# A change to a kernel

A Trainium2 kernel in Tile for eight cores. Each change is traced through the code before it is run; then its result is given, and at the end why.

## The inputs

From the reference program:

~~~python
D_MODEL = 1024
BATCH = 1
SEQ = 512
DEPTH = 2
HEAD_DIM = 64
BLK = 128
NEG = -1e30
RMS_EPS = 1e-6
FOX_HEADS = 8
DIL_HEADS = 8
DIL_BRANCHES = ((128, 1), (512, 4), (2048, 16))
MLA_HEADS = 8
MLA_Q_RANK = 384
MLA_KV_RANK = 256
MLA_NOPE = 64
MLA_ROPE = 32
MLA_V = 64
ROPE_THETA = 10000.0
SWA_Q_HEADS = 8
SWA_KV_HEADS = 2
SWA_WINDOW = 128
N_GROUPS = 4
EXPERTS_PER_GROUP = 8
N_EXPERTS = N_GROUPS * EXPERTS_PER_GROUP
EXPERT_TOPK = 2
D_EXPERT = 256
EVEN_SPLIT = [FOX_HEADS * HEAD_DIM] * 3 + [FOX_HEADS] + [DIL_HEADS * HEAD_DIM] * 3
EVEN_IN = sum(EVEN_SPLIT)
EVEN_MIX = (FOX_HEADS + DIL_HEADS) * HEAD_DIM
ODD_SPLIT = [MLA_Q_RANK, MLA_KV_RANK, MLA_ROPE, SWA_Q_HEADS * HEAD_DIM, SWA_KV_HEADS * HEAD_DIM, SWA_KV_HEADS * HEAD_DIM]
ODD_IN = sum(ODD_SPLIT)
ODD_MIX = MLA_HEADS * MLA_V + SWA_Q_HEADS * HEAD_DIM
N_EVEN = (DEPTH + 1) // 2
N_ODD = DEPTH // 2
kernel_name = "hybrid_fox_dilated_mla_swa_hmoe"
F32 = jnp.float32
~~~

The reference program's inputs, by name, type and shape, before any split over the cores:

~~~text
x: bfloat16 [1, 512, 1024]
attn_norm: bfloat16 [2, 1024]
ffn_norm: bfloat16 [2, 1024]
final_norm: bfloat16 [1024]
e_w_in: bfloat16 [1, 1024, 3080]
e_b_f: bfloat16 [1, 8]
e_w_out: bfloat16 [1, 1024, 1024]
o_w_in: bfloat16 [1, 1024, 1440]
o_q_norm: bfloat16 [1, 384]
o_kv_norm: bfloat16 [1, 256]
o_w_uq: bfloat16 [1, 384, 768]
o_w_ukv: bfloat16 [1, 256, 1024]
o_sinks: bfloat16 [1, 8]
o_w_out: bfloat16 [1, 1024, 1024]
moe_w_group: bfloat16 [2, 1024, 4]
moe_b_group: bfloat16 [2, 4]
moe_w_router: bfloat16 [2, 1024, 32]
moe_b_router: bfloat16 [2, 32]
moe_w_gate: bfloat16 [2, 4, 8, 1024, 256]
moe_w_up: bfloat16 [2, 4, 8, 1024, 256]
moe_w_down: bfloat16 [2, 4, 8, 256, 1024]
~~~

## The kernel

This version passes the check below. Parts that the changes do not touch are left out, as marked.

~~~python
import numpy as np
import ml_dtypes
import concourse.bass as bass
from concourse import mybir
BF = mybir.dt.bfloat16
HF = mybir.dt.float16
F32 = mybir.dt.float32
U32 = mybir.dt.uint32
ACTF = mybir.ActivationFunctionType
ALU = mybir.AluOpType
AX = mybir.AxisListType
ALL8 = ("core_a", "core_b", "hbm")
GROUPS = [list(range(8))]
P = 128
CAP = 64
NEG = -1e30
EPS = 1e-6
QSC = 96.0 ** -0.5
def input_shard_spec():
    return {
        "e_b_f": (None, ALL8),
        "o_sinks": (None, ALL8),
        "o_w_uq": (None, None, ALL8),
        "o_w_ukv": (None, None, ALL8),
        "moe_w_gate": (None, ("core_a", "core_b"), "hbm", None, None),
        "moe_w_up": (None, ("core_a", "core_b"), "hbm", None, None),
        "moe_w_down": (None, ("core_a", "core_b"), "hbm", None, None),
    }
# ... lines 29 to 65 left out
def _rope():
    inv = 10000.0 ** (-np.arange(0, 32, 2, dtype=np.float64) / 32)
    ang = np.arange(512)[:, None] * inv[None, :]
    return np.cos(ang), np.sin(ang)
def _f32_tables():
# ... lines 71 to 81 left out
    for n, a in cols.items():
        off[n] = (c, a.shape[1])
        c += a.shape[1]
        parts.append(np.asarray(a, np.float32))
    return np.concatenate(parts, 1).astype(np.float32), off
def _slope_rows():
    t = np.arange(512)
    r = np.zeros((8, 3, 512), np.float32)
    for h in range(8):
        s = 2.0 ** -(h + 1)
        r[h, 0] = s * (t // 256) * 256
        r[h, 1] = s * (t % 256)
    return r.astype(np.float16)
def kernel(tc, ins, outs):
    nc = tc.nc
# ... lines 97 to 106 left out
    pos_np = (2.0 ** -(np.arange(8) + 1))[:, None, None] * (np.arange(4)[None, None, :] * P + np.arange(P)[None, :, None])
    idb_d = nc.inline_tensor(np.eye(P).astype(ml_dtypes.bfloat16), name="identbt")
    pos_d = nc.inline_tensor(pos_np.astype(np.float32), name="slopepos")
    x = ins["x"]
    from contextlib import ExitStack
    with ExitStack() as st:
        cp = st.enter_context(tc.sbuf_pool(name="cp", bufs=1))
        wp = st.enter_context(tc.sbuf_pool(name="wp", bufs=1))
        bp = st.enter_context(tc.sbuf_pool(name="bp", bufs=3))
        ap = st.enter_context(tc.sbuf_pool(name="ap", bufs=1))
        kp = st.enter_context(tc.sbuf_pool(name="kp", bufs=2))
        sp = st.enter_context(tc.sbuf_pool(name="sp", bufs=2))
        pp = st.enter_context(tc.psum_pool(name="pp", bufs=7))
        wmp = st.enter_context(tc.psum_pool(name="wmp", bufs=1))
        ET = mybir.EngineType
        st.enter_context(tc.manual_schedule(engines={ET.SP, ET.PE}))
        def ps(shape, dt=F32, name="ps"):
            return pp.tile(shape, dt, name=name, tag="ps")
        def warm(n, rhs, w=None):
            wt = wmp.tile([P, 512], F32, name="warm", tag="warm")
            for _ in range(n):
                nc.tensor.matmul(wt[:], lhsT=(w or identh)[:], rhs=rhs, start=True, stop=True)
        gate_n = [0]
        def sp_gate(src):
            d = nc.dram_tensor("gate%d" % gate_n[0], [1, 1], src.dtype)
            gate_n[0] += 1
            nc.sync.dma_start(out=d[:, :], in_=src)
        def big(shape, dt, name):
            return bp.tile(shape, dt, name=name, tag="big")
        pre = cp.tile([P, 8], F32, name="pre")
        nc.vector.memset(pre[:], 0.0)
        nc.scalar.activation(pre[:, 4:8], pre[:, 0:4], ACTF.Exp)
        xt = big([P, 4, 1024], BF, "xt")
        for i in range(4):
            nc.sync.dma_start(out=xt[:, i, :], in_=x[0, i * P:(i + 1) * P, :])
        identb = cp.tile([P, P], BF, name="identb")
        nc.scalar.dma_start(out=identb[:], in_=idb_d[:, :])
        g0b = cp.tile([P, 8], BF, name="g0b")
        nc.scalar.dma_start(out=g0b[:], in_=ins["attn_norm"][0].rearrange("(k p) -> p k", p=P))
        g0 = cp.tile([P, 8], F32, name="g0")
        nc.gpsimd.tensor_copy(g0[:], g0b[:])
        identh = cp.tile([P, P], HF, name="identh")
        nc.gpsimd.tensor_copy(identh[:], identb[:])
        onesf = cp.tile([P, P], F32, name="onesf")
        nc.gpsimd.memset(onesf[:], 1.0)
        w0 = wp.tile([P, 8, 385], BF, name="w0", tag="w0")
        win = ins["e_w_in"][0]
        bfb = cp.tile([P, 1], BF, name="bfb")
        cb = cp.tile([P, cb_np.shape[1]], BF, name="cb")
        for c, base in ((6, 1536), (0, 0), (1, 1544), (2, 512), (3, 2056), (None, 0), (4, 1024), (5, 2568)):
            if c is None:
                nc.sync.dma_start(out=bfb[:], in_=ins["e_b_f"][0].partition_broadcast(P))
                nc.sync.dma_start(out=cb[:], in_=cb_d[:, :])
                continue
            if c == 6:
                src = win[:, bass.ds(pid + base, 1)]
                dst = w0[:, :, 384:385]
            else:
                src = win[:, bass.ds(pid * 64 + base, 64)]
                dst = w0[:, :, c * 64:(c + 1) * 64]
            nc.sync.dma_start(out=dst, in_=src.rearrange("(k p) c -> p k c", p=P))
        cf = cp.tile([P, cf_np.shape[1]], F32, name="cf")
        def C(n, a=0, b=None):
            o, w = cbo[n]
            return cb[:, o + a:o + (w if b is None else b)]
        def CF(n):
            o, w = cfo[n]
            return cf[:, o:o + w]
        ident = C("ident")
        xo = ap.tile([P, 512], BF, name="xo")
        for h in range(2):
            nc.sync.dma_start(out=xo[h * 64:(h + 1) * 64, :], in_=x[0, bass.ds(pid * 64, 64), h * 512:(h + 1) * 512])
        qa = [ap.tile([P, 512], HF, name="qa%d" % h) for h in range(2)]
        ka = [ap.tile([P, 512], HF, name="ka%d" % h) for h in range(2)]
        nc.vector.memset(qa[0][64:67, :], 16.0)
        nc.vector.memset(qa[1][64:67, :], 1.0)
        nc.sync.dma_start(out=ka[1][64:67, :], in_=slope_d[bass.ds(pid, 1), :, :].rearrange("a r t -> (a r) t"))
        wo_t = [wp.tile([P, 8, 1024], BF, name="wo%d" % l, tag="wo") for l in range(1)]
        def load_wo(wt, src):
            for hh in range(2):
                for half in range(2):
                    nc.sync.dma_start(
                        out=wt[half * 64:(half + 1) * 64, :, hh * 512:(hh + 1) * 512],
                        in_=src[half * 512:(half + 1) * 512, hh * 512:(hh + 1) * 512].rearrange("(r p) d -> p r d", p=64))
        load_wo(wo_t[0], ins["e_w_out"][0])
        def moe_small(l):
            wr_b = cp.tile([P, 8, 40], BF, name="wrb%d" % l)
            nc.gpsimd.memset(wr_b[:, :, 4:8], 0.0)
            nc.sync.dma_start(out=wr_b[:, :, 0:4], in_=ins["moe_w_group"][l].rearrange("(k p) c -> p k c", p=P))
            nc.sync.dma_start(out=wr_b[:, :, 8:40], in_=ins["moe_w_router"][l].rearrange("(k p) c -> p k c", p=P))
            gf = cp.tile([P, 8], BF, name="gf%d" % l)
            nc.sync.dma_start(out=gf[:], in_=ins["ffn_norm"][l].rearrange("(k p) -> p k", p=P))
            wr = cp.tile([P, 8, 40], F32, name="wr%d" % l)
            nc.gpsimd.tensor_tensor(out=wr[:], in0=wr_b[:], in1=gf[:].unsqueeze(2).to_broadcast([P, 8, 40]), op=ALU.mult)
            bb = cp.tile([64, 40], BF, name="bb%d" % l)
            nc.gpsimd.memset(bb[:, 4:8], -3e38)
            nc.sync.dma_start(out=bb[:, 0:4], in_=ins["moe_b_group"][l].partition_broadcast(64))
            nc.sync.dma_start(out=bb[:, 8:40], in_=ins["moe_b_router"][l].partition_broadcast(64))
            gf32 = cp.tile([P, 8], F32, name="gff%d" % l)
            nc.gpsimd.tensor_copy(gf32[:], gf[:])
            return wr, bb, gf32
        def gbc(src, name):
            g = cp.tile([P, 512], BF, name=name)
            for h in range(2):
                nc.sync.dma_start(out=g[h * 64:(h + 1) * 64, :], in_=src[h * 512:(h + 1) * 512].partition_broadcast(64))
            return g
        def expert_loads(l):
            res, up, down = [], [], []
            for e in range(4):
                t = [wp.tile([P, 8, 256], BF, name="wg%d_%d" % (l, e), tag="wg%d" % e),
                     wp.tile([P, 8, 256], BF, name="wu%d_%d" % (l, e), tag="wu%d" % e),
                     wp.tile([P, 2, 1024], BF, name="wd%d_%d" % (l, e), tag="wd%d" % e)]
                res.append(t)
                for n, dst, lst in (("moe_w_gate", t[0], up), ("moe_w_up", t[1], up), ("moe_w_down", t[2], down)):
                    lst.append(lambda n=n, dst=dst, e=e: nc.sync.dma_start(out=dst[:], in_=ins[n][l, 0, e].rearrange("(k p) f -> p k f", p=P)))
            return res, up, down
        ms = [moe_small(0)]
        nc.sync.dma_start(out=cf[:], in_=cf_d[:, :])
        iou = cp.tile([64, 32], U32, name="iou")
# ... lines 226 to 230 left out
        invn = cp.tile([P, 1], F32, name="invn")
        nc.gpsimd.memset(invn[0:64, :], 1.0 / 384)
        nc.gpsimd.memset(invn[64:128, :], 1.0 / 256)
        negh = cp.tile([P, 4], F32, name="negh")
        nc.gpsimd.memset(negh[:], -0.5)
        def pow_rsqrt(dst, src):
            nc.gpsimd.tensor_tensor(out=dst, in0=src, in1=negh[0:src.shape[0], 0:src.shape[-1]], op=ALU.pow)
        warm(4, identb[:].unsqueeze(1).to_broadcast([P, 4, P]), identb)
        hT = big([P, 8, 512], BF, "hT")
        w0h = big([P, 8, 385], HF, "w0h")
        ss = sp.tile([P, 4], F32, name="ss")
        rs = sp.tile([P, 4], F32, name="rs")
        def square(i, eng):
            junk = kp.tile([P, 1024], BF, name="junk")
            if eng:
                nc.scalar.activation(junk[:], xt[:, i, :], ACTF.Square, accum_out=ss[:, i:i + 1])
            else:
                nc.vector.scalar_tensor_tensor(out=junk[:], in0=xt[:, i, :], scalar=1.0, in1=xt[:, i, :], op0=ALU.mult, op1=ALU.mult, accum_out=ss[:, i:i + 1])
        def scale_w(c, w, eng):
            eng.tensor_tensor(out=w0h[:, :, c:c + w], in0=w0[:, :, c:c + w], in1=g0b[:].unsqueeze(2).to_broadcast([P, 8, w]), op=ALU.mult)
        for i2 in range(2):
            square(i2 * 2, 1)
            square(i2 * 2 + 1, 0 if i2 == 0 else 1)
            tps = []
            for k2 in range(4):
                t = ps([P, 2, 256], BF, "tp")
                for kk in range(2):
                    for i in range(2):
                        k = k2 * 2 + kk
                        nc.tensor.transpose(t[:, kk, i * P:(i + 1) * P], xt[:, i2 * 2 + i, k * P:(k + 1) * P], identb[:])
                dst = hT[:, k2 * 2:k2 * 2 + 2, i2 * 256:(i2 + 1) * 256]
                if k2 == 3:
                    nc.scalar.copy(dst, t[:])
                else:
                    nc.vector.tensor_copy(dst, t[:])
        scale_w(384, 1, nc.gpsimd)
        mm_ = sp.tile([P, 4], F32, name="mm_")
        nc.vector.tensor_scalar(out=mm_[:], in0=ss[:], scalar1=1.0 / 1024, scalar2=EPS, op0=ALU.mult, op1=ALU.add)
        pow_rsqrt(rs[:], mm_[:])
        for k in range(8):
            nc.vector.tensor_scalar_mul(w0h[:, k, 0:256], w0[:, k, 0:256], g0[:, k:k + 1])
        for k in range(8):
            if k % 2:
                nc.vector.tensor_scalar_mul(w0h[:, k, 256:384], w0[:, k, 256:384], g0[:, k:k + 1])
            else:
                nc.scalar.activation(w0h[:, k, 256:384], w0[:, k, 256:384], ACTF.Copy, scale=g0[:, k:k + 1])
        zp = ps([P, 4], F32, "zp")
        for i in range(4):
            for k in range(8):
                nc.tensor.matmul(zp[:, i:i + 1], lhsT=hT[:, k, i * P:(i + 1) * P], rhs=w0h[:, k, 384:385], start=k == 0, stop=k == 7)
        dg = ap.tile([P, 4, P], F32, name="dg", tag="hf")
        for i in range(4):
            nc.vector.tensor_scalar(out=dg[:, i, :], in0=identb[:], scalar1=rs[:, i:i + 1], scalar2=None, op0=ALU.mult)
        qkp = []
        for t in range(2):
            q = ps([P, 512], F32, "qk")
            for k in range(8):
                nc.tensor.matmul(q[:], lhsT=w0h[:, k, t * P:(t + 1) * P], rhs=hT[:, k, :], start=k == 0, stop=k == 7)
            qkp.append(q)
            if t == 0:
                rbp = ps([P, 512], F32, "rbp")
                nc.tensor.matmul(rbp[:], lhsT=onesf[:], rhs=dg[:].rearrange("p i t -> p (i t)"), start=True, stop=True)
                rbc = ap.tile([P, 512], F32, name="rbc", tag="G0")
                nc.vector.tensor_copy(rbc[:], rbp[:])
        for h in (1, 0):
            sl_ = slice(h * 64, (h + 1) * 64)
            nc.vector.scalar_tensor_tensor(out=qa[h][0:64, :], in0=qkp[0][sl_, :], scalar=0.125, in1=rbc[sl_, :], op0=ALU.mult, op1=ALU.mult)
            nc.vector.tensor_tensor(out=ka[h][0:64, :], in0=qkp[1][sl_, :], in1=rbc[sl_, :], op=ALU.mult)
        zt = sp.tile([P, 4], F32, name="zt")
        nc.vector.tensor_tensor(out=zt[:], in0=zp[:], in1=rs[:], op=ALU.mult)
        nc.vector.tensor_scalar(out=zt[:], in0=zt[:], scalar1=bfb[:], scalar2=None, op0=ALU.add)
        vt = ap.tile([P, 4, P], HF, name="vt")
        for i in range(4):
            v = ps([P, P], F32, "v")
            for k in range(8):
                nc.tensor.matmul(v[:], lhsT=hT[:, k, i * P:(i + 1) * P], rhs=w0h[:, k, 256:384], start=k == 0, stop=k == 7)
            nc.scalar.activation(vt[:, i, :], v[:], ACTF.Copy, scale=rs[:, i:i + 1])
        az = sp.tile([P, 4], F32, name="az")
        nc.vector.scalar_tensor_tensor(out=az[:], in0=zt[:], scalar=-1.0, in1=zt[:], op0=ALU.mult, op1=ALU.min)
        ez = sp.tile([P, 4], F32, name="ez")
        nc.scalar.activation(ez[:], az[:], ACTF.Exp)
        lz = sp.tile([P, 4], F32, name="lz")
        nc.scalar.activation(lz[:], ez[:], ACTF.Ln, bias=1.0)
        nc.scalar.activation(pre[:, 4:8], lz[:], ACTF.Exp)
        mz = sp.tile([P, 4], F32, name="mz")
        nc.vector.tensor_scalar(out=mz[:], in0=zt[:], scalar1=-1.0, scalar2=0.0, op0=ALU.mult, op1=ALU.max)
        nlf = sp.tile([P, 4], F32, name="nlf")
        nc.vector.tensor_add(nlf[:], mz[:], lz[:])
        def split3(dst, src, n):
            r1 = sp.tile([P, 4], F32, name="r1")
            r2 = sp.tile([P, 4], F32, name="r2")
            nc.vector.tensor_copy(dst[:, :, 0], src)
            nc.vector.tensor_sub(r1[:, :n], src, dst[:, :, 0])
            nc.vector.tensor_copy(dst[:, :, 1], r1[:, :n])
            nc.vector.tensor_sub(r2[:, :n], r1[:, :n], dst[:, :, 1])
            nc.vector.tensor_copy(dst[:, :, 2], r2[:, :n])
        l3 = sp.tile([P, 4, 3], BF, name="l3")
        split3(l3, nlf[:], 4)
        def attend_all(jobs, OT, eng_of, hooks):
            n_jobs = len(jobs)
            st_ = [dict() for _ in jobs]
            def stage_s(t):
                J = jobs[t]
                i, j0 = J["i"], J["j0"]
                n = (i + 1 - j0) * P
                S = ps([P, 512], F32, "S")
                nc.tensor.matmul(S[:, :n], lhsT=J["Q"][0:J["kd"], i * P:(i + 1) * P], rhs=J["K"][0:J["kd"], j0 * P:(i + 1) * P], start=True, stop=True)
                for (m, a, b) in J["masks"]:
                    nc.tensor.matmul(S[:, a:b], lhsT=ident, rhs=m, start=False, stop=True, skip_group_check=True)
                st_[t]["S"], st_[t]["n"] = S, n
            def stage_max(t):
                J, S, n = jobs[t], st_[t]["S"], st_[t]["n"]
                nm = ap.tile([P, 1], F32, name="nm", bufs=4)
                nc.vector.tensor_reduce(out=nm[:], in_=S[:, :n], axis=AX.X, op=ALU.max, negate=True)
                if J["sink"] is not None:
                    nm2 = ap.tile([P, 1], F32, name="nm2", bufs=4)
                    nc.vector.tensor_scalar(out=nm2[:], in0=nm[:], scalar1=J["sink"][1], scalar2=None, op0=ALU.min)
                    nm = nm2
                st_[t]["nm"] = nm
            def stage_exp(t):
                J, S, n, nm = jobs[t], st_[t]["S"], st_[t]["n"], st_[t]["nm"]
                pb = ap.tile([P, 512], HF, name="pb", bufs=4)
                den = ap.tile([P, 2], F32, name="den", bufs=4)
                nc.scalar.activation(pb[:, :n], S[:, :n], ACTF.Exp, bias=nm[:], accum_out=den[:, 0:1])
                if J["sink"] is not None:
                    nc.scalar.activation(den[:, 1:2], J["sink"][0], ACTF.Exp, bias=nm[:])
                st_[t]["pb"], st_[t]["den"] = pb, den
            def stage_norm(t):
                J, den = jobs[t], st_[t]["den"]
                if J["sink"] is not None:
                    nc.vector.tensor_scalar(out=den[:, 0:1], in0=den[:, 0:1], scalar1=den[:, 1:2], scalar2=None, op0=ALU.add)
                rc = ap.tile([P, 1], F32, name="rc", bufs=4)
                nc.vector.reciprocal(rc[:], den[:, 0:1])
                st_[t]["rc"] = rc
            def stage_t(t):
                J, n, pb = jobs[t], st_[t]["n"], st_[t]["pb"]
                pt = ps([P, 512], HF, "pt")
                for j in range(n // P):
                    nc.tensor.transpose(pt[:, j * P:(j + 1) * P], pb[:, j * P:(j + 1) * P], identh[:])
                st_[t]["pt"] = pt
            def stage_cp(t):
                n, pt = st_[t]["n"], st_[t]["pt"]
                pts = ap.tile([P, 512], HF, name="pts", bufs=3)
                if eng_of(t):
                    nc.scalar.copy(pts[:, :n], pt[:, :n])
                else:
                    nc.vector.tensor_copy(pts[:, :n], pt[:, :n])
                st_[t]["pts"] = pts
            def stage_pv(t):
                J, n, pts = jobs[t], st_[t]["n"], st_[t]["pts"]
                o = ps([P, 64], F32, "o")
                nb = n // P
                for j in range(nb):
                    nc.tensor.matmul(o[:], lhsT=pts[:, j * P:(j + 1) * P], rhs=J["v"](j + J["j0"]), start=j == 0, stop=j == nb - 1)
                h = J["half"] * 64
                nc.vector.tensor_scalar_mul(ob[:, J["i"], h:h + 64], o[:], st_[t]["rc"][:])
            def stage_out(t):
                J = jobs[t]
                if not J["last"]:
                    return
                i = J["i"]
                ot = ps([P, P], HF, "ot")
                nc.tensor.transpose(ot[:], ob[:, i, :], identh[:])
                nc.scalar.copy(OT[:, i * P:(i + 1) * P], ot[:])
            ob = ap.tile([P, 4, P], HF, name="ob")
            Q0 = jobs[0]["Q"][:, :] if jobs[0]["kd"] == P else identh[:].unsqueeze(1).to_broadcast([P, 4, P])
            with tc.manual_schedule(engines={ET.DVE, ET.Activation}):
                ok = lambda t: 0 <= t < n_jobs
                ok = lambda t: 0 <= t < n_jobs
                stage_s(0)
                for s_ in range(n_jobs + 4):
                    if ok(s_ + 1):
                        stage_s(s_ + 1)
                    if ok(s_):
                        stage_max(s_)
                        stage_exp(s_)
                    if ok(s_ - 2):
                        stage_norm(s_ - 2)
                        stage_t(s_ - 2)
                        stage_cp(s_ - 2)
                    if s_ in hooks:
                        hooks[s_]()
                    warm(1, Q0)
                    if ok(s_ - 3):
                        stage_pv(s_ - 3)
                    if ok(s_ - 4):
                        stage_out(s_ - 4)
        def a2a_o(OT):
            oall = ap.tile([P, 8, 64], HF, name="oall")
            with tc.collective(replica_groups=GROUPS, shared_outs=[oall[:]], sems=1) as cc:
                (r,) = cc.sems
                cc.remote_dma_broadcast_einops(oall[:], OT[:].rearrange("p (s u) -> p s u", s=8), remote_sem=r, rearrange="R p S u -> S p R u")
                cc.wait_inc(r, 16, acquire=[oall[:]])
            return oall
        def wout(oall, wt, res):
            y = ps([P, 512], F32, "wo")
            for r in range(8):
                for h in range(2):
                    nc.tensor.matmul(y[h * 64:(h + 1) * 64, :], lhsT=oall[:, r, :], rhs=wt[:, r, h * 512:(h + 1) * 512], start=r == 0, stop=r == 7)
            hn = ap.tile([P, 512], F32, name="hres", bufs=2)
            nc.vector.tensor_add(hn[:], y[:], res)
            return hn
        def rstd_of(h):
            junk = kp.tile([P, 512], BF, name="junk2", bufs=1)
            s1 = sp.tile([P, 1], F32, name="s1")
            nc.scalar.activation(junk[:], h[:], ACTF.Square, accum_out=s1[:])
            s2 = ps([P, 1], F32, "s2")
            nc.tensor.matmul(s2[:], lhsT=CF("pair"), rhs=s1[:], start=True, stop=True)
            m = sp.tile([P, 1], F32, name="m2")
            nc.vector.tensor_scalar(out=m[:], in0=s2[:], scalar1=1.0 / 1024, scalar2=EPS, op0=ALU.mult, op1=ALU.add)
            r = sp.tile([P, 1], F32, name="r2_")
            pow_rsqrt(r[:], m[:])
            return r
        def normed(h, g, dt, name):
            r = rstd_of(h)
            o = ap.tile([P, 512], dt, name=name)
            nc.vector.scalar_tensor_tensor(out=o[:], in0=h[:], scalar=r[:], in1=g[:], op0=ALU.mult, op1=ALU.mult)
            return o, r
        def moe_slots(l, hall, gat, gfn, pos, Y, ST, after_g):
            G0 = ap.tile([P, 4, 4, CAP], BF, name="G0")
            G = ap.tile([P, 4, 4, CAP], HF, name="G")
            GG = ap.tile([P, 4, 4, CAP], BF, name="GG")
            for j in range(4):
                nc.vector.tensor_tensor(out=G0[:, j], in0=C("iota1").unsqueeze(1).to_broadcast([P, 4, CAP]), in1=pos[:, j, :].unsqueeze(2).to_broadcast([P, 4, CAP]), op=ALU.is_equal)
                nc.scalar.activation(G[:, j], G0[:, j], ACTF.Copy, scale=gat[:, j, 4:5])
            for j in range(4):
                nc.gpsimd.tensor_tensor(out=GG[:, j], in0=G0[:, j], in1=gat[:, j, 0:4].unsqueeze(2).to_broadcast([P, 4, CAP]), op=ALU.mult)
            after_g()
            XT = ap.tile([P, 8, 4 * CAP], HF, name="XT")
# ... lines 460 to 468 left out
            aT = ap.tile([P, 2, 4, CAP], BF, name="aT")
            for ep in range(2):
# ... lines 471 to 479 left out
                th = kp.tile([P, 256], F32, name="th")
                gv = gp[:].rearrange("p m e s -> p (m e s)")
                nc.scalar.activation(th[:], gv, ACTF.Tanh, scale=0.5)
                a1 = kp.tile([P, 256], F32, name="a1")
# ... lines 484 to 502 left out
        def scatter(ST, Y, hh, j):
            sc = ps([P, 512], F32, "sc")
            for ep in range(2):
                nc.tensor.matmul(sc[:], lhsT=ST[:, ep, j * P:(j + 1) * P], rhs=Y[hh][:, ep, :], start=ep == 0, stop=ep == 1)
            return sc
        def moe(l, h1, after_hall, after_gat, after_rcv, n_warm=12):
            wr, bb, gfn = ms[l]
            hn = ap.tile([P, 512], BF, name="hn")
# ... lines 511 to 515 left out
            gat = ap.tile([P, 4, 5], F32, name="gat")
            gt = ap.tile([64, 8, 5], F32, name="gt")
# ... lines 518 to 521 left out
            hf = ap.tile([P, 4, P], F32, name="hf")
# ... lines 523 to 529 left out
            lg = sp.tile([64, 40], F32, name="lg")
            nc.vector.scalar_tensor_tensor(out=lg[:], in0=lp[:], scalar=r[0:64, :], in1=bb[:], op0=ALU.mult, op1=ALU.add)
            gm = sp.tile([64, 8], F32, name="gm")
            gi = sp.tile([64, 8], U32, name="gi")
            nc.vector.max_with_indices(gm[:], gi[:], lg[:, 0:8])
            ng = sp.tile([64, 4], F32, name="ng")
            nc.vector.tensor_tensor(out=ng[:], in0=iou[0:64, 0:4], in1=gi[:, 0:1].to_broadcast([64, 4]), op=ALU.not_equal)
            lm = sp.tile([64, 4], F32, name="lm")
            nc.vector.tensor_scalar(out=lm[:], in0=lg[:, 0:4], scalar1=gm[:, 0:1], scalar2=None, op0=ALU.subtract)
            me = sp.tile([64, 32], F32, name="me")
            nc.vector.scalar_tensor_tensor(out=me[:].rearrange("p (g e) -> p g e", g=4), in0=ng[:].unsqueeze(2).to_broadcast([64, 4, 8]), scalar=NEG,
                                           in1=lg[:, 8:40].rearrange("p (g e) -> p g e", g=4), op0=ALU.mult, op1=ALU.add)
            eg = sp.tile([64, 4], F32, name="eg")
            gs = sp.tile([64, 1], F32, name="gs")
            nc.scalar.activation(eg[:], lm[:], ACTF.Exp, accum_out=gs[:])
            ev = sp.tile([64, 8], F32, name="ev")
            ei = sp.tile([64, 8], U32, name="ei")
            nc.vector.max_with_indices(ev[:], ei[:], me[:])
            ee = sp.tile([64, 1], F32, name="ee")
            nc.scalar.activation(ee[:], ev[:, 0:1], ACTF.Exp, scale=-1.0, bias=ev[:, 1:2])
            oh = sp.tile([64, 2, 32], F32, name="oh")
            nc.vector.tensor_tensor(out=oh[:], in0=iou[0:64, :].unsqueeze(1).to_broadcast([64, 2, 32]), in1=ei[:, 0:2].unsqueeze(2).to_broadcast([64, 2, 32]), op=ALU.is_equal)
            dn = sp.tile([64, 1], F32, name="dn")
            nc.vector.scalar_tensor_tensor(out=dn[:], in0=ee[:], scalar=1.0, in1=gs[:], op0=ALU.add, op1=ALU.mult)
            t2 = sp.tile([64, 32], F32, name="t2")
            nc.vector.scalar_tensor_tensor(out=t2[:], in0=oh[:, 1, :], scalar=ee[:], in1=oh[:, 0, :], op0=ALU.mult, op1=ALU.add)
            rd = sp.tile([64, 1], F32, name="rd")
# ... lines 557 to 563 left out
            A = sp.tile([P, 4, 4], BF, name="A")
# ... lines 565 to 569 left out
            pos = sp.tile([P, 4, 4], HF, name="pos")
# ... lines 571 to 575 left out
            mxc = sp.tile([P, 1], F32, name="mxc")
            mxi = sp.tile([P, 1], mybir.dt.int32, name="mxi")
            def count():
                nc.vector.tensor_reduce(out=mxc[:], in_=cn_[:], axis=AX.X, op=ALU.max)
                nc.vector.tensor_copy(mxi[:], mxc[:])
            Y = [ap.tile([P, 2, 512], BF, name="Y", bufs=2) for _ in range(2)]
            ST = ap.tile([P, 2, 512], BF, name="ST")
            moe_slots(l, hall, gat, gfn, pos, Y, ST, count)
            load = nc.values_load(mxi[0:1, 0:1], min_val=0, max_val=512)
            rcv = [ap.tile([P, 2, 512], BF, name="rcv", bufs=4) for _ in range(4)]
            ysb = [ap.tile([P, 2, 512], BF, name="ysb", bufs=4) for _ in range(4)]
            def send(q):
                cc.remote_dma_broadcast_einops(rcv[q][:], ysb[q][:], remote_sem=cc.sems[q], rearrange="R (S p) j f -> S (R p) j f", sizes=dict(p=16))
            with tc.collective(replica_groups=GROUPS, shared_outs=[t[:] for t in rcv], sems=4) as cc:
                with tc.If(load > CAP, preferred_fallthrough_block=False) as br:
                    yx = big([P, 4, 1024], BF, "yx")
                    nc.vector.memset(yx[:], 0.0)
                    def add_round(Y, ST):
                        for hh in range(2):
                            for j in range(4):
                                sc = scatter(ST, Y, hh, j)
                                yv = yx[:, j, hh * 512:(hh + 1) * 512]
                                nc.vector.tensor_tensor(out=yv, in0=sc[:], in1=yv, op=ALU.add)
# ... lines 599 to 605 left out
                    for q in range(4):
                        hh, jp = q // 2, q % 2
                        nc.vector.tensor_copy(ysb[q][:], yx[:, jp * 2:jp * 2 + 2, hh * 512:(hh + 1) * 512])
                        send(q)
                with br.Else():
                    for q in range(4):
                        hh, jp = q // 2, q % 2
                        for jj in range(2):
                            sc = scatter(ST, Y, hh, jp * 2 + jj)
                            if jj:
                                nc.scalar.copy(ysb[q][:, jj, :], sc[:])
                            else:
                                nc.vector.tensor_copy(ysb[q][:, jj, :], sc[:])
                        send(q)
                for q in range(4):
                    cc.wait_inc(cc.sems[q], 16, acquire=[rcv[q][:]])
            after_rcv(rcv)
            warm(4, rcv[0][:, 0, :])
            y = ps([P, 512], F32, "ysum")
            for q in range(4):
                hh, jp = q // 2, q % 2
                for jj in range(2):
                    j = jp * 2 + jj
                    nc.tensor.matmul(y[hh * 64:(hh + 1) * 64, :], lhsT=C("sel", j * 64, j * 64 + 64), rhs=rcv[q][:, jj, :], start=j == 0, stop=j == 3)
            warm(6, rcv[0][:, 0, :])
            h2 = ap.tile([P, 512], F32, name="hres", bufs=2)
            nc.vector.tensor_add(h2[:], y[:], h1[:])
            return h2
        OT = ap.tile([P, 512], HF, name="OT")
        hk = {}
        def hook0():
            hk["cps"] = ps([P, 4, 3], F32, "cps")
            for i in range(4):
                for j in range(i + 1):
                    nc.tensor.matmul(hk["cps"][:, i, :], lhsT=C("tri") if j == i else C("ones"), rhs=l3[:, j, :], start=j == 0, stop=j == i)
        def hook1():
            cn = sp.tile([P, 4], F32, name="cn")
            nc.vector.tensor_reduce(out=cn[:], in_=hk["cps"][:], axis=AX.X, op=ALU.add)
            hk["c3"] = sp.tile([P, 4, 3], BF, name="c3")
            split3(hk["c3"], cn[:], 4)
        def hook2():
            ct = ps([3, 512], BF, "ct")
            for i in range(4):
                nc.tensor.transpose(ct[:, i * P:(i + 1) * P], hk["c3"][:, i, :], ident)
            nc.vector.tensor_scalar_mul(ka[0][64:67, :], ct[:], 1.0 / 16)
        jobs = []
        for i in (3, 2, 1, 0):
            n = (i + 1) * P
            jobs.append(dict(i=i, j0=0, Q=qa[1], K=ka[1], kd=67, v=lambda j: vt[:, j, 64:128], half=1, last=False, sink=None,
                             masks=[(C("thi", (3 - i) * P), 0, n), (C("tlo", (3 - i) * P), 0, n)]))
        for i in (3, 2, 1, 0):
            jobs.append(dict(i=i, j0=0, Q=qa[0], K=ka[0], kd=67, v=lambda j: vt[:, j, 0:64], half=0, last=True, sink=None,
                             masks=[(C("causal"), i * P, (i + 1) * P)]))
        attend_all(jobs, OT, lambda t: t % 3 == 2, {0: hook0, 1: hook1, 2: hook2})
        warm(5, OT[:])
        oall = a2a_o(OT)
        wo1 = wp.tile([P, 8, 1024], BF, name="wo1_", tag="wo")
        wl = wp.tile([P, 8, 672], BF, name="wl")
        owin = ins["o_w_in"][0]
        ws = wp.tile([P, 8, 192], BF, name="ws")
        def load_ws():
            kvo = nc.sync.snap(nc.sync.snap(pid // 4) * 64)
            for c, off in ((0, pid * 64 + 672), (1, kvo + 1184), (2, kvo + 1312)):
                nc.sync.dma_start(out=ws[:, :, c * 64:(c + 1) * 64], in_=owin[:, bass.ds(off, 64)].rearrange("(k p) c -> p k c", p=P))
        def load_wl():
            nc.sync.dma_start(out=wl[:], in_=owin[:, 0:672].rearrange("(k p) c -> p k c", p=P))
        qs = ap.tile([P, 512], HF, name="qs")
        ks = ap.tile([P, 512], HF, name="ks")
        nc.gpsimd.memset(qs[64:67, :], 1.0)
        nc.sync.dma_start(out=ks[64:67, :], in_=slope_d[bass.ds(pid, 1), :, :].rearrange("a r t -> (a r) t"))
        L1 = {}
        def load_small1():
            uq = cp.tile([P, 3, 96], BF, name="uq")
            nc.sync.dma_start(out=uq[:], in_=ins["o_w_uq"][0].rearrange("(k p) c -> p k c", p=P))
            qnb = cp.tile([P, 3], BF, name="qnb")
            nc.sync.dma_start(out=qnb[:], in_=ins["o_q_norm"][0].rearrange("(k p) -> p k", p=P))
            ukv = cp.tile([P, 2, P], BF, name="ukv")
            nc.sync.dma_start(out=ukv[:], in_=ins["o_w_ukv"][0].rearrange("(k p) c -> p k c", p=P))
            kvb = cp.tile([P, 2], BF, name="kvb")
            nc.sync.dma_start(out=kvb[:], in_=ins["o_kv_norm"][0].rearrange("(k p) -> p k", p=P))
            qn = cp.tile([P, 3], F32, name="qn")
            kvn = cp.tile([P, 2], F32, name="kvn")
            nc.gpsimd.tensor_copy(qn[:], qnb[:])
            nc.gpsimd.tensor_copy(kvn[:], kvb[:])
            wuq = cp.tile([P, 3, P], HF, name="wuq")
            wkv = cp.tile([P, 2, P], HF, name="wkv")
            for k in range(3):
                nc.gpsimd.tensor_scalar(out=wuq[:, k, 0:96], in0=uq[:, k, :], scalar1=qn[:, k:k + 1], scalar2=None, op0=ALU.mult)
                nc.gpsimd.tensor_scalar(out=wuq[:, k, 96:112], in0=uq[:, k, 80:96], scalar1=qn[:, k:k + 1], scalar2=-1.0, op0=ALU.mult, op1=ALU.mult)
                nc.gpsimd.tensor_scalar(out=wuq[:, k, 112:128], in0=uq[:, k, 64:80], scalar1=qn[:, k:k + 1], scalar2=None, op0=ALU.mult)
            for k in range(2):
                nc.gpsimd.tensor_scalar(out=wkv[:, k, :], in0=ukv[:, k, :], scalar1=kvn[:, k:k + 1], scalar2=None, op0=ALU.mult)
            rk = cp.tile([P, 64], F32, name="rk")
            nc.sync.dma_start(out=rk[64:128, :], in_=rk_d[bass.ds(pid * 64, 64), :])
            snk = cp.tile([P, 1], BF, name="snk")
            nc.sync.dma_start(out=snk[:], in_=ins["o_sinks"][0].partition_broadcast(P))
            spos = cp.tile([P, 4], F32, name="spos")
            nc.sync.dma_start(out=spos[:], in_=pos_d[bass.ds(pid, 1), :, :].rearrange("a p i -> (a p) i"))
            snkf = cp.tile([P, 2, 4], F32, name="snkf")
            nc.gpsimd.tensor_tensor(out=snkf[:, 0, :], in0=spos[:], in1=snk[:].to_broadcast([P, 4]), op=ALU.add)
            nc.gpsimd.tensor_scalar(out=snkf[:, 1, :], in0=snkf[:, 0, :], scalar1=-1.0, scalar2=None, op0=ALU.mult)
            ms.append(moe_small(1))
            g1 = gbc(ins["attn_norm"][1], "g1")
            gfin = gbc(ins["final_norm"], "gfin")
            L1.update(locals())
        sp_gate(oall[0:1, 0, 0:1])
        up0[4]()
        def g_gat0(t):
            sp_gate(t[0:1, 0, 0:1])
            for f in up0[5:] + down0:
                f()
            load_small1()
            load_ws()
        later = []
        def issue(n):
            for _ in range(n):
                later.pop(0)()
        def nothing(t):
            pass
        def g_rcv0(r):
            e1, up1, down1 = expert_loads(1)
            ew.append(e1)
            sp_gate(r[3][0:1, 0, 0:1])
            later.extend(up1 + down1)
            load_wl()
# ... lines 731 to 737 left out
        hbT = ap.tile([P, 4, P], HF, name="hbT")
# ... lines 739 to 752 left out
        ln = ap.tile([P, 384], HF, name="ln")
        sl = sp.tile([P, 2], F32, name="sl")
        nc.gpsimd.memset(sl[hi, 1:2], 0.0)
        jl = kp.tile([P, 512], BF, name="junk2", bufs=1)
        nc.scalar.activation(jl[:, 0:256], lat[:, 0:256], ACTF.Square, accum_out=sl[:, 0:1])
        nc.scalar.activation(jl[0:64, 256:384], lat[0:64, 256:384], ACTF.Square, accum_out=sl[0:64, 1:2])
        ra = sp.tile([P, 32], F32, name="ra")
        rb = sp.tile([P, 32], F32, name="rb")
# ... lines 761 to 766 left out
        ml = sp.tile([P, 1], F32, name="ml")
        nc.vector.scalar_tensor_tensor(out=ml[:], in0=sl[:, 0:1], scalar=sl[:, 1:2], in1=invn[:], op0=ALU.add, op1=ALU.mult)
        nc.vector.tensor_scalar(out=ml[:], in0=ml[:], scalar1=EPS, scalar2=None, op0=ALU.add)
        rl = sp.tile([P, 1], F32, name="rl")
# ... lines 771 to 777 left out
        lts = ap.tile([P, 384], HF, name="lts")
        nc.vector.tensor_copy(lts[:], lt[:].rearrange("p b u -> p (b u)"))
        la = ap.tile([P, 6, 512], HF, name="la")
# ... lines 781 to 788 left out
        def hTk(k):
            return hT4[:, (k % 4) * 2 + k // 4, :]
# ... lines 791 to 795 left out
        vv = ap.tile([P, 4, P], HF, name="vv", tag="vt")
# ... lines 797 to 801 left out
        OT1 = ap.tile([P, 512], HF, name="OT")
        qm = ap.tile([P, 512], HF, name="qm", tag="qa0")
        km = ap.tile([P, 512], HF, name="km", tag="ka0")
        jobs = []
# ... lines 806 to 812 left out
        def mla_q():
            pq = ps([P, 512], F32, "pq")
            for k in range(3):
                nc.tensor.matmul(pq[:], lhsT=wuq[:, k, :], rhs=la[:, 2 * k, :], start=k == 0, stop=k == 2)
            nc.vector.tensor_tensor(out=qm[:], in0=pq[:], in1=CF("ropeq"), op=ALU.mult)
        def mla_k():
            pk = ps([P, 512], F32, "pk")
            for k in range(2):
                nc.tensor.matmul(pk[0:64, :], lhsT=wkv[:, k, 0:64], rhs=la[:, 2 * k + 1, :], start=k == 0, stop=k == 1)
            nc.scalar.copy(km[0:64, :], pk[0:64, :])
            nc.gpsimd.tensor_copy(km[64:128, :], la[64:128, 5, :])
        def mla_v():
            v = ps([P, 4, 64], F32, "vs")
            for i in range(4):
                for k in range(2):
                    nc.tensor.matmul(v[:, i, :], lhsT=la[:, 2 * k + 1, i * P:(i + 1) * P], rhs=wkv[:, k, 64:128], start=k == 0, stop=k == 1)
            nc.scalar.copy(vv[:, :, 0:64], v[:])
# ... lines 830 to 835 left out
        def g_gat1(t):
            sp_gate(t[0:1, 0, 0:1])
            issue(len(later))
# ... lines 839 to 851 left out
~~~

## The check

Each version is built for the chip and then run in the instruction-level simulator with its race detector on. The run must end, and the outputs must be finite and agree with the reference within bounds. A version can fail by a data race, a semaphore race, a deadlock, NaN or inf, wrong values, a read of memory that it has not written, or a refusal by the build. The simulator fills memory that was never written with NaN and refuses most reads of bytes that still belong to an earlier tile. Tile gives a tile its slot at its first write; tiles of one tag take their slots in the order in which the code first writes them, while other ready work may be reordered; a deadlock over slots is found when the kernel is built. The race detector takes semaphore waits and drains, with what follows from them, as order. Queue order serves between TensorE's matmuls and transposes, except in the row-tile case below; on another engine it does not order a compute instruction's write after an earlier compute instruction's read, whatever the distance. It also counts as data races, when nothing orders them, two engines on one PSUM bank and 32-partition quadrant, reads included; two matmuls from different row tiles of one tiling mode into one bank and quadrant; and two Pool instructions in which different Q7 cores both read or both write the same 16 partitions, the cores being counted from each operand's start partition. A wait on an engine's compute instruction covers its earlier compute instructions. Most reads of SBUF or PSUM bytes last written under another tensor's name are refused, padding included.

## Change 1, to the kernel above

~~~diff
--- before.py
+++ after.py
@@ -135,25 +135,23 @@
             return bp.tile(shape, dt, name=name, tag="big")
         pre = cp.tile([P, 8], F32, name="pre")
         nc.vector.memset(pre[:], 0.0)
+        wz = cp.tile([P, P], HF, name="wz")
+        nc.vector.memset(wz[:], 0.0)
         nc.scalar.activation(pre[:, 4:8], pre[:, 0:4], ACTF.Exp)
         xt = big([P, 4, 1024], BF, "xt")
+        w0 = wp.tile([P, 8, 385], BF, name="w0", tag="w0")
+        win = ins["e_w_in"][0]
+        identb = cp.tile([P, P], BF, name="identb")
+        nc.scalar.dma_start(out=identb[:], in_=idb_d[:, :])
+        g0r = cp.tile([8, P], BF, name="g0r")
+        nc.scalar.dma_start(out=g0r[:], in_=ins["attn_norm"][0].rearrange("(k p) -> k p", p=P))
         for i in range(4):
             nc.sync.dma_start(out=xt[:, i, :], in_=x[0, i * P:(i + 1) * P, :])
-        identb = cp.tile([P, P], BF, name="identb")
-        nc.scalar.dma_start(out=identb[:], in_=idb_d[:, :])
-        g0b = cp.tile([P, 8], BF, name="g0b")
-        nc.scalar.dma_start(out=g0b[:], in_=ins["attn_norm"][0].rearrange("(k p) -> p k", p=P))
-        g0 = cp.tile([P, 8], F32, name="g0")
-        nc.gpsimd.tensor_copy(g0[:], g0b[:])
         identh = cp.tile([P, P], HF, name="identh")
         nc.gpsimd.tensor_copy(identh[:], identb[:])
-        onesf = cp.tile([P, P], F32, name="onesf")
-        nc.gpsimd.memset(onesf[:], 1.0)
-        w0 = wp.tile([P, 8, 385], BF, name="w0", tag="w0")
-        win = ins["e_w_in"][0]
         bfb = cp.tile([P, 1], BF, name="bfb")
         cb = cp.tile([P, cb_np.shape[1]], BF, name="cb")
-        for c, base in ((6, 1536), (0, 0), (1, 1544), (2, 512), (3, 2056), (None, 0), (4, 1024), (5, 2568)):
+        for c, base in ((0, 0), (1, 1544), (2, 512), (3, 2056), (6, 1536), (None, 0), (4, 1024), (5, 2568)):
             if c is None:
                 nc.sync.dma_start(out=bfb[:], in_=ins["e_b_f"][0].partition_broadcast(P))
                 nc.sync.dma_start(out=cb[:], in_=cb_d[:, :])
@@ -235,87 +233,13 @@
         nc.gpsimd.memset(negh[:], -0.5)
         def pow_rsqrt(dst, src):
             nc.gpsimd.tensor_tensor(out=dst, in0=src, in1=negh[0:src.shape[0], 0:src.shape[-1]], op=ALU.pow)
-        warm(4, identb[:].unsqueeze(1).to_broadcast([P, 4, P]), identb)
-        hT = big([P, 8, 512], BF, "hT")
-        w0h = big([P, 8, 385], HF, "w0h")
+        warm(9, wz[:].unsqueeze(1).to_broadcast([P, 4, P]), wz)
+        hT = big([P, 8, 512], HF, "hT")
+        g0 = cp.tile([P, 8], F32, name="g0")
         ss = sp.tile([P, 4], F32, name="ss")
         rs = sp.tile([P, 4], F32, name="rs")
-        def square(i, eng):
-            junk = kp.tile([P, 1024], BF, name="junk")
-            if eng:
-                nc.scalar.activation(junk[:], xt[:, i, :], ACTF.Square, accum_out=ss[:, i:i + 1])
-            else:
-                nc.vector.scalar_tensor_tensor(out=junk[:], in0=xt[:, i, :], scalar=1.0, in1=xt[:, i, :], op0=ALU.mult, op1=ALU.mult, accum_out=ss[:, i:i + 1])
-        def scale_w(c, w, eng):
-            eng.tensor_tensor(out=w0h[:, :, c:c + w], in0=w0[:, :, c:c + w], in1=g0b[:].unsqueeze(2).to_broadcast([P, 8, w]), op=ALU.mult)
-        for i2 in range(2):
-            square(i2 * 2, 1)
-            square(i2 * 2 + 1, 0 if i2 == 0 else 1)
-            tps = []
-            for k2 in range(4):
-                t = ps([P, 2, 256], BF, "tp")
-                for kk in range(2):
-                    for i in range(2):
-                        k = k2 * 2 + kk
-                        nc.tensor.transpose(t[:, kk, i * P:(i + 1) * P], xt[:, i2 * 2 + i, k * P:(k + 1) * P], identb[:])
-                dst = hT[:, k2 * 2:k2 * 2 + 2, i2 * 256:(i2 + 1) * 256]
-                if k2 == 3:
-                    nc.scalar.copy(dst, t[:])
-                else:
-                    nc.vector.tensor_copy(dst, t[:])
-        scale_w(384, 1, nc.gpsimd)
-        mm_ = sp.tile([P, 4], F32, name="mm_")
-        nc.vector.tensor_scalar(out=mm_[:], in0=ss[:], scalar1=1.0 / 1024, scalar2=EPS, op0=ALU.mult, op1=ALU.add)
-        pow_rsqrt(rs[:], mm_[:])
-        for k in range(8):
-            nc.vector.tensor_scalar_mul(w0h[:, k, 0:256], w0[:, k, 0:256], g0[:, k:k + 1])
-        for k in range(8):
-            if k % 2:
-                nc.vector.tensor_scalar_mul(w0h[:, k, 256:384], w0[:, k, 256:384], g0[:, k:k + 1])
-            else:
-                nc.scalar.activation(w0h[:, k, 256:384], w0[:, k, 256:384], ACTF.Copy, scale=g0[:, k:k + 1])
-        zp = ps([P, 4], F32, "zp")
-        for i in range(4):
-            for k in range(8):
-                nc.tensor.matmul(zp[:, i:i + 1], lhsT=hT[:, k, i * P:(i + 1) * P], rhs=w0h[:, k, 384:385], start=k == 0, stop=k == 7)
-        dg = ap.tile([P, 4, P], F32, name="dg", tag="hf")
-        for i in range(4):
-            nc.vector.tensor_scalar(out=dg[:, i, :], in0=identb[:], scalar1=rs[:, i:i + 1], scalar2=None, op0=ALU.mult)
-        qkp = []
-        for t in range(2):
-            q = ps([P, 512], F32, "qk")
-            for k in range(8):
-                nc.tensor.matmul(q[:], lhsT=w0h[:, k, t * P:(t + 1) * P], rhs=hT[:, k, :], start=k == 0, stop=k == 7)
-            qkp.append(q)
-            if t == 0:
-                rbp = ps([P, 512], F32, "rbp")
-                nc.tensor.matmul(rbp[:], lhsT=onesf[:], rhs=dg[:].rearrange("p i t -> p (i t)"), start=True, stop=True)
-                rbc = ap.tile([P, 512], F32, name="rbc", tag="G0")
-                nc.vector.tensor_copy(rbc[:], rbp[:])
-        for h in (1, 0):
-            sl_ = slice(h * 64, (h + 1) * 64)
-            nc.vector.scalar_tensor_tensor(out=qa[h][0:64, :], in0=qkp[0][sl_, :], scalar=0.125, in1=rbc[sl_, :], op0=ALU.mult, op1=ALU.mult)
-            nc.vector.tensor_tensor(out=ka[h][0:64, :], in0=qkp[1][sl_, :], in1=rbc[sl_, :], op=ALU.mult)
-        zt = sp.tile([P, 4], F32, name="zt")
-        nc.vector.tensor_tensor(out=zt[:], in0=zp[:], in1=rs[:], op=ALU.mult)
-        nc.vector.tensor_scalar(out=zt[:], in0=zt[:], scalar1=bfb[:], scalar2=None, op0=ALU.add)
+        l3 = sp.tile([P, 4, 3], BF, name="l3")
         vt = ap.tile([P, 4, P], HF, name="vt")
-        for i in range(4):
-            v = ps([P, P], F32, "v")
-            for k in range(8):
-                nc.tensor.matmul(v[:], lhsT=hT[:, k, i * P:(i + 1) * P], rhs=w0h[:, k, 256:384], start=k == 0, stop=k == 7)
-            nc.scalar.activation(vt[:, i, :], v[:], ACTF.Copy, scale=rs[:, i:i + 1])
-        az = sp.tile([P, 4], F32, name="az")
-        nc.vector.scalar_tensor_tensor(out=az[:], in0=zt[:], scalar=-1.0, in1=zt[:], op0=ALU.mult, op1=ALU.min)
-        ez = sp.tile([P, 4], F32, name="ez")
-        nc.scalar.activation(ez[:], az[:], ACTF.Exp)
-        lz = sp.tile([P, 4], F32, name="lz")
-        nc.scalar.activation(lz[:], ez[:], ACTF.Ln, bias=1.0)
-        nc.scalar.activation(pre[:, 4:8], lz[:], ACTF.Exp)
-        mz = sp.tile([P, 4], F32, name="mz")
-        nc.vector.tensor_scalar(out=mz[:], in0=zt[:], scalar1=-1.0, scalar2=0.0, op0=ALU.mult, op1=ALU.max)
-        nlf = sp.tile([P, 4], F32, name="nlf")
-        nc.vector.tensor_add(nlf[:], mz[:], lz[:])
         def split3(dst, src, n):
             r1 = sp.tile([P, 4], F32, name="r1")
             r2 = sp.tile([P, 4], F32, name="r2")
@@ -324,8 +248,86 @@
             nc.vector.tensor_copy(dst[:, :, 1], r1[:, :n])
             nc.vector.tensor_sub(r2[:, :n], r1[:, :n], dst[:, :, 1])
             nc.vector.tensor_copy(dst[:, :, 2], r2[:, :n])
-        l3 = sp.tile([P, 4, 3], BF, name="l3")
-        split3(l3, nlf[:], 4)
+        def square(i, eng):
+            junk = kp.tile([P, 1024], BF, name="junk")
+            if eng:
+                nc.scalar.activation(junk[:], xt[:, i, :], ACTF.Square, accum_out=ss[:, i:i + 1])
+            else:
+                nc.vector.scalar_tensor_tensor(out=junk[:], in0=xt[:, i, :], scalar=1.0, in1=xt[:, i, :], op0=ALU.mult, op1=ALU.mult, accum_out=ss[:, i:i + 1])
+        def transposes(i2, on_act):
+            for k2 in range(4):
+                t = ps([P, 2, 256], BF, "tp")
+                for kk in range(2):
+                    k = k2 * 2 + kk
+                    for i in range(2):
+                        nc.tensor.transpose(t[:, kk, i * P:(i + 1) * P], xt[:, i2 * 2 + i, k * P:(k + 1) * P], identb[:])
+                    dst = hT[:, k, i2 * 256:(i2 + 1) * 256]
+                    if k in on_act:
+                        nc.scalar.activation(dst, t[:, kk, :], ACTF.Copy, scale=g0[:, k:k + 1])
+                    else:
+                        nc.vector.tensor_scalar_mul(dst, t[:, kk, :], g0[:, k:k + 1])
+        def proj(t):
+            q = ps([P, 512], F32, "qk")
+            for k in range(8):
+                nc.tensor.matmul(q[:], lhsT=w0[:, k, t * P:(t + 1) * P], rhs=hT[:, k, :], start=k == 0, stop=k == 7)
+            return q
+        def evac_q(h):
+            sl_ = slice(h * 64, (h + 1) * 64)
+            nc.vector.scalar_tensor_tensor(out=qa[h][0:64, :], in0=qp[sl_, :], scalar=0.125, in1=rbc[sl_, :], op0=ALU.mult, op1=ALU.mult)
+        def evac_k(h):
+            sl_ = slice(h * 64, (h + 1) * 64)
+            nc.vector.tensor_tensor(out=ka[h][0:64, :], in0=kpj[sl_, :], in1=rbc[sl_, :], op=ALU.mult)
+        def v_proj(i):
+            v = ps([P, P], F32, "v")
+            for k in range(8):
+                nc.tensor.matmul(v[:], lhsT=hT[:, k, i * P:(i + 1) * P], rhs=w0[:, k, 256:384], start=k == 0, stop=k == 7)
+            nc.scalar.activation(vt[:, i, :], v[:], ACTF.Copy, scale=rs[:, i:i + 1])
+        with tc.manual_schedule(engines={ET.DVE, ET.Activation}):
+            gp_ = ps([P, 8], BF, "gp_")
+            nc.tensor.transpose(gp_[:], g0r[:], identb[0:8, 0:8])
+            nc.vector.tensor_copy(g0[:], gp_[:])
+            square(0, 1)
+            square(1, 0)
+            transposes(0, (3, 7))
+            square(2, 1)
+            square(3, 1)
+            transposes(1, (6, 7))
+            mm_ = sp.tile([P, 4], F32, name="mm_")
+            nc.vector.tensor_scalar(out=mm_[:], in0=ss[:], scalar1=1.0 / 1024, scalar2=EPS, op0=ALU.mult, op1=ALU.add)
+            pow_rsqrt(rs[:], mm_[:])
+            rh = sp.tile([P, 2, 4], BF, name="rh")
+            nc.vector.tensor_copy(rh[:, 0, :], rs[:])
+            nc.vector.tensor_sub(rh[:, 1, :], rs[:], rh[:, 0, :])
+            qp = proj(0)
+            rbp = ps([P, 512], F32, "rbp")
+            for i in range(4):
+                for t in range(2):
+                    nc.tensor.matmul(rbp[:, i * P:(i + 1) * P], lhsT=rh[:, t, i:i + 1].to_broadcast([P, P]), rhs=identb[:], start=t == 0, stop=t == 1)
+            rbc = ap.tile([P, 512], F32, name="rbc", tag="G0")
+            nc.scalar.copy(rbc[:], rbp[:])
+            evac_q(1)
+            kpj = proj(1)
+            evac_k(1)
+            zp = ps([P, 4], F32, "zp")
+            for i in range(4):
+                for k in range(8):
+                    nc.tensor.matmul(zp[:, i:i + 1], lhsT=hT[:, k, i * P:(i + 1) * P], rhs=w0[:, k, 384:385], start=k == 0, stop=k == 7)
+            zt = sp.tile([P, 4], F32, name="zt")
+            nc.vector.tensor_tensor(out=zt[:], in0=zp[:], in1=rs[:], op=ALU.mult)
+            nc.vector.tensor_scalar(out=zt[:], in0=zt[:], scalar1=bfb[:], scalar2=None, op0=ALU.add)
+            az = sp.tile([P, 4], F32, name="az")
+            nc.vector.scalar_tensor_tensor(out=az[:], in0=zt[:], scalar=-1.0, in1=zt[:], op0=ALU.mult, op1=ALU.min)
+            ez = sp.tile([P, 4], F32, name="ez")
+            nc.scalar.activation(ez[:], az[:], ACTF.Exp)
+            lz = sp.tile([P, 4], F32, name="lz")
+            nc.scalar.activation(lz[:], ez[:], ACTF.Ln, bias=1.0)
+            mz = sp.tile([P, 4], F32, name="mz")
+            nc.vector.tensor_scalar(out=mz[:], in0=zt[:], scalar1=-1.0, scalar2=0.0, op0=ALU.mult, op1=ALU.max)
+            nc.scalar.activation(pre[:, 4:8], lz[:], ACTF.Exp)
+        def fox_gate():
+            nlf = sp.tile([P, 4], F32, name="nlf")
+            nc.vector.tensor_add(nlf[:], mz[:], lz[:])
+            split3(l3, nlf[:], 4)
         def attend_all(jobs, OT, eng_of, hooks):
             n_jobs = len(jobs)
             st_ = [dict() for _ in jobs]
@@ -399,7 +401,7 @@
                 ok = lambda t: 0 <= t < n_jobs
                 stage_s(0)
                 for s_ in range(n_jobs + 4):
-                    if ok(s_ + 1):
+                    if s_ + 1 < n_jobs:
                         stage_s(s_ + 1)
                     if ok(s_):
                         stage_max(s_)
@@ -656,7 +658,17 @@
         for i in (3, 2, 1, 0):
             jobs.append(dict(i=i, j0=0, Q=qa[0], K=ka[0], kd=67, v=lambda j: vt[:, j, 0:64], half=0, last=True, sink=None,
                              masks=[(C("causal"), i * P, (i + 1) * P)]))
-        attend_all(jobs, OT, lambda t: t % 3 == 2, {0: hook0, 1: hook1, 2: hook2})
+        def step0():
+            for i in range(4):
+                v_proj(i)
+            evac_q(0)
+            fox_gate()
+        def step1():
+            hook0()
+            evac_k(0)
+        def step2():
+            hook1()
+        attend_all(jobs, OT, lambda t: t % 3 == 2, {0: step0, 1: step1, 2: step2, 3: hook2})
         warm(5, OT[:])
         oall = a2a_o(OT)
         wo1 = wp.tile([P, 8, 1024], BF, name="wo1_", tag="wo")
~~~

### Trace

1. The hunks, in order.
 - Hunk 1: adds `wz` (HF [128,128], zeroed on DVE). Moves `w0`, `win` and `identb`. Replaces `g0b` (column layout) with `g0r` [8,128]. Drops `onesf` and the early `g0`. Puts column 6 of the `w0` loads after the four 64-wide loads.
 - Hunk 2: `warm(9, ...)` on `wz`. `hT` becomes HF and `w0h` disappears from tag "big". The norm scale now goes into `hT`. Projection, transpose and evacuation become functions, partly called inside a `manual_schedule` of DVE and Activation. `rbp` is built from `rh` and `identb`. `fox_gate` is deferred.
 - Hunk 3: the guard `ok(s_ + 1)` becomes `s_ + 1 < n_jobs`.
 - Hunk 4: hooks become `{0: step0, 1: step1, 2: step2, 3: hook2}`, where `step0` does `v_proj`, `evac_q(0)` and `fox_gate`, `step1` does `hook0` and `evac_k(0)`, and `step2` does `hook1`.

2. Hunk 1, new names. `wz` is written by `nc.vector.memset(wz[:], 0.0)` before `warm` reads it. `g0r` is filled by a DMA on the scalar queue, 8 partitions by 128 elements, from a 1024-element vector. `identb` arrives by DMA and `identh` is copied from it on GpSimd, SBUF to SBUF. No printed line still uses `onesf` or `g0b`. The left-out lines cannot be searched, and nothing is rested on them.

3. Is the `g0` transpose legal? `nc.tensor.transpose(gp_[:], g0r[:], identb[0:8, 0:8])` contracts over 8 partitions and gives [128,8] in BF, the input dtype. Eight 2-byte elements at unit step are four aligned words, which the Trainium skill's PSUM page says land at their own addresses. `nc.vector.tensor_copy(g0[:], gp_[:])` writes all of `g0` before `transposes` reads it. Sound.

4. Transposes: can PE write one half of `t` while DVE or ACT reads the other? Tile `t` is 2*256*2 = 1024 bytes, one bank. For k2=0, PE writes `t[:, 0, 0:128]` and `t[:, 0, 128:256]`, DVE reads `t[:, 0, :]`, then PE writes half 1. The framework tracks dependencies by bank within a tensor, so the write of half 1 waits for that read. For k2=1, i2=0, k=2 goes to DVE and k=3 to ACT: PE, DVE, PE, ACT, each waiting on the one before. For the last, k2=3, i2=1, both halves go to ACT. There is no cycle: DVE and ACT are held in code order and each read depends on transposes already issued. Every `hT[:, k, 0:512]` is covered by i2=0 and i2=1. This costs time only.

5. Projections mix BF `w0` and HF `hT`. The kernel's `wout` multiplies HF `oall` by BF `wt` as well, so the pair of 16-bit types is already in use. `w0` columns 0:385 are filled by the six DMAs c=0..5 and column 384 by c=6. Weights are unscaled and `hT` carries g0, so the product is the same algebra.

6. `rbp`: the stationary operand is `rh[:, t, i:i+1].to_broadcast([P, P])`, giving out[m,n] = sum over k of rh[k]*I[k,n] = rh[n]. The two terms t=0,1 sum to about rs with 16 bits of mantissa. Each i opens with `start=t == 0` and closes before the next i, on disjoint columns, so clearing the bank's bits loses nothing. The zero column step lies in the range that the TensorE page of the Trainium skill gives for fast weight load. `rbc` is copied by ACT before `evac_q(1)` reads it.

7. PSUM slots, tag "ps", 7. Entering the loop, `qp` waits on `evac_q(0)` and `kpj` on `evac_k(0)`. At s_=0: S0 and S1 are written, then four `v` tiles. Live are qp, kpj, S0, S1, leaving 3 for `v`; each `v` is freed by an ACT copy placed after exp(0), whose inputs are ready. `evac_q(0)` then frees qp. At s_=1: kpj, S1, S2, cps; then `evac_k(0)` frees kpj. Neither wait depends on a later allocation, so no deadlock arises here.

8. Deferred gate: `fox_gate` fills `l3` in `step0` (s_=0), `hook0` reads it at s_=1, and `hook1` reads `cps` at s_=2 and fills `c3`. `vt` is written at s_=0 and first read by `stage_pv(0)` at s_=3. `ka[1][0:64]` and `qa[1][0:64]` are written before `stage_s(0)`. These orders hold.

9. The guard of hunk 3: s_ starts at 0, so `s_ + 1` is never negative and the two tests are equal.

10. Is `ka[0]` complete before its first reader? Its writers are `evac_k(0)`, rows 0:64, at s_=1, and in `hook2` `nc.vector.tensor_scalar_mul(ka[0][64:67, :], ct[:], 1.0 / 16)`. The printed setup gives rows 64:67 only to `qa[0]`, `qa[1]` (memsets) and `ka[1]` (DMA); no printed line gives them to `ka[0]`. The readers are jobs 4..7, with `K=ka[0], kd=67`.
 Running the loop:
 - s_=0: `stage_s(1)`, hook `step0`.
 - s_=1: `stage_s(2)`, `step1`.
 - s_=2: `stage_s(3)`, `step2`. Before the change `hook2` ran here.
 - s_=3: first `stage_s(4)`, then max and exp of 3, norm, t and cp of 1, and only then `hooks[3]`, which is `hook2`.
 Job 4 is i=3, j0=0, head 0, and its matmul uses `rhs=J["K"][0:J["kd"], j0 * P:(i + 1) * P]`, that is `ka[0][0:67, 0:512]`. Rows 64, 65 and 66 have no earlier writer in code order.

11. Could scheduling rescue it? PE is in manual order, so `stage_s(4)` precedes the transposes that make `ct`. Dependencies follow code order, so the later DVE write becomes a write after the read and waits for it. The matmul therefore takes rows 64:67 unwritten, on every schedule. With the simulator's fill these are NaN, and since `qa[0][64:67]` is 16.0, all of S4 would become NaN. Jobs 5..7 read after `hook2` and are fine.

12. Ranking. Steps 2 to 9 close or leave only unseen lines. Step 10 is certain and first met at the fifth score matmul: `ka[0][64:67]` is read before anything has written it. The NaN that would follow through exp and the output is its consequence, so a read of never-written memory is the forecast, with NaN on the way as the neighbouring label.

Verdict before the run: it reads memory that it has not written, or goes out of bounds (chance of passing: 4 in 100).

### Result

The version read memory that it had not written, or went out of bounds.

~~~text
concourse.bass_interp.WorkerFailure: Worker process crashed during simulation: 1 (exit code 1), 2 (exit code 1), 3 (exit code 1), 4 (exit code 1), 5 (exit code 1), 6 (exit code 1), 7 (exit code 1), 8 (exit code 1)
Worker 1 raised RuntimeError: Attempt to read data for sbuf tensor ka0_156 (id: 19) accessed memory that's partially uninitialized
(The other workers' errors are in this exception's `raised`, and on stderr.)
~~~

## Trying a fix

Step 10 found it: `ka0_156` is `ka[0]`, "partially uninitialized" because rows 0:64 are written and rows 64:67 are not. `hook2` must precede `stage_s(4)`; the end of `step2`, after `hook1`, is the latest such place. No other deferred write is late.

~~~diff
--- before.py
+++ after.py
@@ -669,5 +669,6 @@
         def step2():
             hook1()
-        attend_all(jobs, OT, lambda t: t % 3 == 2, {0: step0, 1: step1, 2: step2, 3: hook2})
+            hook2()
+        attend_all(jobs, OT, lambda t: t % 3 == 2, {0: step0, 1: step1, 2: step2})
         warm(5, OT[:])
         oall = a2a_o(OT)
~~~

`hook2` now writes `ka[0][64:67]` at s_=2, one pass before `stage_s(4)` reads it. `c3` is filled just before `ct` is transposed, so PE waits for DVE without a cycle. Around that point S3, the pt of job 0, `cps` and `ct` need far fewer than seven slots. What remains is a fault later in the run that the early stop hid, such as the precision of unscaled weights with a scaled `hT`, which seems mild. Chance of passing: 88 in 100.

The patched version passed the check.

The pass confirms that the late `hook2` was the only fault the check meets; no chip ran the patched version. The patch cures it and keeps the rest of the change, without undoing any other hunk. It gives up the trip between `hook1` and `hook2`: the `ct` transposes now follow the `c3` split within s_=2, so PE, in manual order, waits there for DVE. No other printed place shows the slip.

## Why change 1 failed

The rule is that a read takes only what earlier code has written: Tile draws its dependencies in code order, and PE keeps that order here, so a later write cannot feed an earlier matmul. The order comes from the code; the refusal of unwritten bytes is the check's rule. Before the change the same loop was protected by `2: hook2`.

A chip would be harmed too (not run): the matmul would multiply the 16.0 of `qa[0][64:67]` by whatever those rows held.

The trace in hindsight. The forecast was right, by the true cause: step 10 decided it, and step 11 closed the escape through scheduling. Two steps have a false count. Step 5 says "columns 0:385 are filled by the six DMAs c=0..5"; with `c * 64:(c + 1) * 64` and c up to 5 they fill 0:384, and c=6 fills 384:385. Step 1 lists four hunks where the diff has five: its hunk 2 takes in the second and the third, so its hunks 3 and 4 are the fourth and the fifth. The verdict hangs on neither. The NaN of step 11 was not reached, because the read itself was refused. The patched version keeps the remaining changed code, so the accesses closed in steps 3 to 7, among them the `gp_` transpose and the seven PSUM slots, got through the check there; that settles nothing about the chip. Step 2 left the unprinted lines open.

To carry over. When a hook that writes operand rows is moved to a later trip of a software-pipelined loop, find the first trip whose look-ahead stage reads those rows, and check that the hook runs on an earlier trip, or stands before that stage within the same trip.
